# A change to a kernel

A Trainium2 kernel in raw Bass. Each change is traced through the code before it is run; then its result is given, and at the end why.

## The inputs

From the reference program:

~~~python
D_MODEL = 1024
BATCH = 1
SEQ = 512
DEPTH = 1
CHUNK = 64
Q_BLOCK = 128
NORM_EPS = 1e-6
MLA_HEADS = 8
MLA_Q_RANK = 384
MLA_KV_RANK = 256
MLA_NOPE = 64
MLA_ROPE = 32
MLA_QK_DIM = MLA_NOPE + MLA_ROPE
MLA_V = 64
ROPE_THETA = 10000.0
FOX_HEADS = 8
FOX_HEAD_DIM = 64
FOX_WIDTH = FOX_HEADS * FOX_HEAD_DIM
SSM_HEADS = 16
SSM_HEAD_DIM = 64
SSM_INNER = SSM_HEADS * SSM_HEAD_DIM
SSM_GROUPS = 2
SSM_STATE = 128
SSM_CONV = 4
SSM_XBC = SSM_INNER + 2 * SSM_GROUPS * SSM_STATE
D_FF = 2816
FFN_CONV = 3
N_BRANCH = 3
MLA_OUT = MLA_HEADS * MLA_V
MLA_IN = MLA_Q_RANK + MLA_KV_RANK + MLA_ROPE
FOX_IN = 3 * FOX_WIDTH + FOX_HEADS
SSM_IN = SSM_INNER + SSM_XBC + SSM_HEADS
GATE_IN = N_BRANCH * D_MODEL
D_IN = MLA_IN + FOX_IN + SSM_IN + GATE_IN
PLE_DIM = 256
BRANCH_WIDTH = D_MODEL // 2
N_BRANCH_2 = 4
SG_BLOCK = 128
SG_GROUPS = 4
SG_WIDTH = BRANCH_WIDTH
GLA_HEADS = 4
GLA_DK = 64
GLA_DV = BRANCH_WIDTH // GLA_HEADS
GLA_RANK = 16
GLA_TAU = 16.0
ATT_HEADS = 8
ATT_BAND = 9
def setup_inputs(seed=0):
    out = dict(first_inputs(seed))
    for name, value in second_inputs(seed + 1).items():
        if name != "x":
            out[name + "_2"] = value
    return out
def setup_inputs(seed=0):
    import zlib
    import numpy as np
    out = dict(_drawn_inputs(seed))
    spreads = {}
    factors = {'norm_mix_g': 3.041,
     'b_gate': 8.0,
     'mla_q_norm_g': 8.0,
     'mla_kv_norm_g': 8.0,
     'mla_q_gain': 8.0,
     'mla_k_gain': 8.0,
     'fox_q_gain': 8.0,
     'fox_k_gain': 8.0,
     'ssm_conv_b': 22.78,
     'ssm_D': 180.979,
     'ssm_norm_g': 20.242,
     'norm_ffn_g': 3.566,
     'ffn_conv_b': 7.219,
     'sg_ln_g_2': 42.073,
     'sg_ln_b_2': 172.765,
     'gla_b_a_2': 5.881,
     'gla_norm_g_2': 37.459,
     'conv_dw_b_2': 19.132,
     'conv_ln_g_2': 145.233,
     'conv_ln_b_2': 200.0,
     'b_gate_2': 29.6,
     'norm3_g_2': 200.0,
     'b_ple_gate_2': 200.0,
     'norm1_g_2': 2.783,
     'sg_b_2': 29.363,
     'gla_w_a2_2': 3.502,
     'att_rel_bias_2': 24.466,
     'norm2_g_2': 8.0,
     'p_2': 8.0,
     'w_ple_gate_2': 8.0,
     'w_ple_2': 8.0}
    for name, (base, spread) in spreads.items():
        noise = np.random.default_rng([zlib.crc32(name.encode()), seed]).standard_normal(out[name].shape)
        drawn = base * np.exp(spread * noise) if base else spread * noise
        out[name] = __import__('jax').numpy.asarray(drawn.astype(out[name].dtype))
    for name, factor in factors.items():
        out[name] = (out[name] * factor).astype(out[name].dtype)
    return out
~~~

## The kernel

This version passes the check below. Parts that the changes do not touch are left out, as marked.

~~~python
from contextlib import ExitStack
import numpy as np
import concourse.bass as bass
from concourse import mybir
F32 = mybir.dt.float32
F32R = mybir.dt.float32r
I32 = mybir.dt.int32
ALU = mybir.AluOpType
ACT = mybir.ActivationFunctionType
AX = mybir.AxisListType.X
P = 128
EPS = 1e-6
# ... lines 13 to 19 stand in the diff
    KT = DM // P
    ROPE = 32
    NOPE = 64
    DQ = NOPE + ROPE
    HEADS = 8
    HD = 64
    SH = A["ssm_D"].shape[1]
    QR = A["mla_w_uq"].shape[1]
    KVR = A["mla_w_ukv"].shape[1]
    DFF = A["ffn_w_down"].shape[1]
    FT = DFF // P
    FA = FT // 2 + 1
    RING = 3
    SLAB = 256 * KT
    NB = 8
# ... lines 35 to 42 left out
    first, second = ([(n, *x) for x in branch_order(4)] for n in range(2))
# ... lines 44 to 50 left out
    with ExitStack() as ctx:
        def sb(name, shape, dt=F32):
            return ctx.enter_context(nc.sbuf_tensor(name, shape, dt))
        def sem(name):
            return ctx.enter_context(nc.semaphore(name))
        with ExitStack() as again:
            spare_r = again.enter_context(nc.sbuf_tensor("spare_r", [P, NT * DM], F32R))
        X = sb("X", [P, NT, DM])
# ... lines 59 to 69 left out
        WH = sb("WH", [P, RING, SLAB], F32R)
        with ExitStack() as again:
            WL = again.enter_context(nc.sbuf_tensor("WL", [P, RING, SLAB], F32R))
# ... lines 73 to 78 stand in the diff
        ident = sb("ident", [P, P])
        ones = sb("ones", [P, P])
        with ExitStack() as again:
# ... lines 82 to 84 left out
        stat = sb("stat", [P, 64])
# ... lines 86 to 99 left out
        ps = [ctx.enter_context(nc.psum_tensor(f"ps{i}", [P, 512], F32)) for i in range(NB)]
        def split_at(off, *shape):
            return at(off, *shape, area=arena_r)
# ... lines 103 to 119 left out
        def gate_tile(tag, i, c):
            if tag == "G2" and i == 0:
                return at(18432, 4, S)[:, c, :]
            G = gate_places(tag)[0]
# ... lines 124 to 128 left out
        def plain(ap):
            return ap.bitcast(F32)
        def at(off, *shape, area=None):
            n = int(np.prod(shape))
            v = (arena if area is None else area)[:, off:off + n]
            if len(shape) == 1:
                return v
            names = "abcd"[:len(shape)]
            return v.rearrange(f"p ({' '.join(names)}) -> p {' '.join(names)}",
                               **{c: s for c, s in zip(names, shape)})
        def bc(ap, shape):
            return ap.to_broadcast(shape)
        pe_done = sem("pe_done")
        bank_free = [sem(f"bank_free{b}") for b in range(NB)]
        slab_in = [sem(f"slab_in{b}") for b in range(RING)]
        slab_hi = sem("slab_hi")
        slab_lo = sem("slab_lo")
        slab_piece = sem("slab_piece")
        hi_ready = sem("hi_ready")
# ... lines 148 to 160 left out
        ple_in = sem("ple_in")
# ... lines 162 to 174 left out
        xn_ready = sem("xn_ready")
# ... lines 176 to 201 left out
        prod_ready = sem("prod_ready")
# ... lines 203 to 206 left out
        h_ready = sem("h_ready")
# ... lines 208 to 232 left out
        xw_ready = sem("xw_ready")
# ... lines 234 to 239 stand in the diff
        def param(name, ap, n):
            start = place[-1][1] + place[-1][2] if place else 0
            if start // P != (start + n - 1) // P:
# ... lines 243 to 248 stand in the diff
            n = (s // 2 % NT + 1) * P
# ... lines 250 to 300 left out
        HOME, DONE = {}, {}
        slabs = []
        release = []
        stage_slabs = []
        stage_done = []
        XN, JUNK = 16384, 20480
# ... lines 307 to 314 left out
        slab_of = {}
        def use(eng, name):
            eng.wait_ge(pe_done, DONE[name])
            return ps[HOME[name][0]]
        def freed(ins, name):
            ins.then_inc(bank_free[HOME[name][0]], 1)
# ... lines 321 to 330 stand in the diff
        @block.tensor
        def _(pe):
            parts = [0]
            def bank(name, counted=True, pinned=None, hold=False):
                if pinned is None:
                    pinned = ring.pop(0)
                    if not hold:
                        ring.append(pinned)
                HOME[name] = (pinned, uses[pinned])
                if counted:
                    DONE[name] = len(DONE) + 1
                slab_of[name] = len(slabs) - 1
                if uses[pinned]:
                    pe.wait_ge(bank_free[pinned], uses[pinned])
                uses[pinned] += 1
                return ps[pinned]
            ring, uses = list(range(NB)), [0] * NB
            def slab(kt, cols, *pieces):
                i = len(slabs)
# ... lines 350 to 362 stand in the diff
                    for k in range(kt):
                        sl = slice(c0 + c * P, c0 + (c + 1) * P)
                        mm = product(b[:, :], [x[:, k, sl] for x in w], src(k), k == 0, k == kt - 1)
                    mm.then_inc(pe_done, 1)
                    if between is not None and c == tiles // 2 - 1:
                        between()
            def gemm_t(name, w, kt, c0, n, src, half=0):
                for t in range(NT):
                    b = bank((name, t, half))
                    for k in range(kt):
                        mm = product(b[:, 0:n], src(k, t), [x[:, k, c0:c0 + n] for x in w], k == 0, k == kt - 1)
# ... lines 374 to 419 left out
            def gemm_f_by_halves(name, w, tiles, between=None):
                banks = [bank((name, c), counted=False) for c in range(tiles)]
                for half in range(2):
# ... lines 423 to 426 left out
                    cols = slice(half * S // 2, (half + 1) * S // 2)
                    for k in range(KT):
                        normed(k, half)
                        for c in range(tiles):
                            mm = product(banks[c][:, cols], [x[:, k, c * P:(c + 1) * P] for x in w],
                                         [HH[:, k, cols], HL[:, k, cols]], k == 0, k == KT - 1)
                            if half == 1 and k == KT - 1:
                                mm.then_inc(pe_done, 1)
# ... lines 435 to 442 stand in the diff
            def norm_half(half):
                tag, n, _ = norm_now
                pe.wait_ge(xn_ready, NT * n + 2 * half + 2)
                for i in range(KT // 2):
                    b = bank((tag, half, i))
# ... lines 448 to 454 stand in the diff
                    tag, j, pair, t = step_of(tags, step)
# ... lines 456 to 614 left out
            def pe_ssm():
# ... lines 616 to 624 left out
                SS, EB = at(19456, S), at(25088, NT, P)
# ... lines 626 to 746 left out
            def pe_wout(tag, name, need, off):
                mg = pair(off, KT)
                full = A[name][0].rearrange("(k p) n -> p k n", p=P)
                asked = [0]
                def src(k, t):
                    if asked[0] <= k:
                        pe.wait_ge(merged_ready, need - KT + k + 1)
                        asked[0] = k + 1
                    return [m[:, k, t * P:(t + 1) * P] for m in mg]
                for half in range(2):
                    gemm_t_long(tag, full, 512 * half, src, half)
            def pe_down(tag, name, k0, kn, need):
                full = A[name][0].rearrange("(k p) n -> p k n", p=P)
                ht = pair(0, kn)
                asked = [0]
                def src(k, t):
                    if asked[0] <= k:
                        pe.wait_ge(h_ready, need - kn + k + 1)
                        asked[0] = k + 1
                    return [h[:, k, t * P:(t + 1) * P] for h in ht]
                for half in range(2):
                    gemm_t_long(tag, full, 512 * half, src, half, k0, kn)
# ... lines 769 to 903 left out
            def pe_convin():
                for j in range(2):
                    for name, c in (("cg", 4624), ("ca", 4112)):
# ... lines 907 to 909 left out
                        else:
                            gemm_f(name, w, KT, 0, 2, hn, 2 * j)
                        slab_read()
            def column_sums(name, src, nth):
# ... lines 914 to 927 stand in the diff
                def beside(t):
                    if t == 1:
                        norm_half(1)
                    if t == 3:
                        pe.wait_ge(ple_in, 16)
# ... lines 933 to 949 left out
                for t in range(NT):
                    b = bank(("pg", t, 1))
                    for k in range(KT):
                        if t == 0 and k == 4:
                            ws.append(slab(4, 512, full[:, 4:8, 512:1024]))
                        mm = product(b[:, :], hnt(k, t), [x[:, k % 4, :] for x in ws[k // 4]], k == 0, k == KT - 1)
                    mm.then_inc(pe_done, 1)
                slab_read()
            program = {
                "init": lambda: (pe_init(), norm("n1", 0)), "mla": pe_mla,
                "ssm": pe_ssm, "gates1": pe_gates1,
                "wout1": lambda: (pe_wout("wo1", "w_out", 8, 8192), norm("n2", 1)), "ffn1a": lambda: pe_ffn1(0, FA),
# ... lines 962 to 970 stand in the diff
                stage_slabs.append(len(slabs) - 1)
                stage_done.append(len(DONE))
        @block.sync
        def _(sp):
            def parameters():
                sp.wait_ge(rows_zero, 1)
# ... lines 977 to 983 left out
                sp.dma_start(kgr[:, :], A["mla_k_gain"][0, NOPE:DQ].partition_broadcast(P)).then_inc(small_in, 16)
                sp.dma_start(drow[:, :], A["ssm_D"][0].partition_broadcast(P)).then_inc(small_in, 16)
                sp.dma_start(hb[32:32 + HEADS, 0:1], A["fox_b_f"].rearrange("l h -> h l"), allow_slow_non_contiguous=True).then_inc(small_in, 16)
                sp.dma_start(hb[96:96 + SH, 1:2], A["ssm_dt_bias"].rearrange("l h -> h l"), allow_slow_non_contiguous=True).then_inc(small_in, 16)
                sp.dma_start(hb[0:SH, 2:3], A["ssm_A_log"].rearrange("l h -> h l"), allow_slow_non_contiguous=True).then_inc(small_in, 16)
# ... lines 989 to 995 stand in the diff
                        sp.dma_start(X[:, t, :], xr[:, t, :]).then_inc(x_in[t], 16)
                    for ap, start, n in first_params[1:]:
                        sp.dma_start(rows[start % P:start % P + n, start // P, 0:ap.shape[1]], ap)\
# ... lines 999 to 1003 left out
                dst = W[:, i % RING, 0:kt * cols].rearrange("p (k n) -> p k n", k=kt)
# ... lines 1005 to 1121 left out
        def _(act):
            chain = [0]
            roots = [0]
            made = [0]
            def split(upto):
# ... lines 1127 to 1135 stand in the diff
                sl = slice(q * n, q * n + n)
                act.wait_ge(slab_in[j % RING], 16 * loaded(j))
                ins = act.activation(WH[:, j % RING, sl], W[:, j % RING, sl], ACT.Copy)
# ... lines 1139 to 1143 left out
            def result(name):
                split(slab_of[name] + 1)
                return use(act, name)
# ... lines 1147 to 1154 left out
            def act_init():
                xr = A["x"][0].rearrange("(t p) d -> p t d", p=P)
# ... lines 1157 to 1168 stand in the diff
                        b = use(act, (f"n{n + 1}", half, k // 2))
                        act.activation(HH[:, k, cols], b[:, k % 2 * 256:k % 2 * 256 + 256], ACT.Copy,
                                       scale=pcol(gain, k)).then_inc(hi_ready, 1)
                if tag is None:
# ... lines 1173 to 1182 left out
                    for t in range(2, NT):
                        act.wait_ge(x_in[t], 16)
                        square(t, n)
# ... lines 1186 to 1199 stand in the diff
                for now in range(steps + LAG):
# ... lines 1201 to 1426 left out
            def act_only_splits(tag):
                for half in range(2):
                    split(slab_of[tag, 0, half] + 1)
# ... lines 1430 to 1436 left out
                def high(i):
                    act.wait_ge(prod_ready, i + 1)
                    act.activation(hh[:, i - i0, :], p[:, i % 2, :], ACT.Copy).then_inc(hi_ready, 1)
# ... lines 1440 to 1545 left out
            def act_convin():
                G = at(8192, 4, S)
# ... lines 1548 to 1551 left out
            def act_conv_squares():
                y, sq = at(CONV, 4, S), at(18432, 4, S)
                for c in range(4):
                    act.wait_ge(conv_centred, c + 1)
                    act.activation(sq[:, c, :], y[:, c, :], ACT.Square).then_inc(conv_squared, 1)
            def act_conv_out():
                y = at(CONV, 4, S)
                for c in range(4):
# ... lines 1560 to 1582 stand in the diff
                wp = slab_of["pp", 0, 0]
                split(wp)
                for k in range(2):
                    b = use(act, ("pT", k))
                    act.activation(pt[:, k, :], b[:, :], ACT.Copy).then_inc(hi_ready, 1)
# ... lines 1588 to 1614 left out
            program = {
# ... lines 1616 to 1618 left out
                "ffn1a": lambda: act_ffn1(0, FA),
                "down1a": lambda: act_only_splits("dn1a"), "ffn1b": lambda: act_ffn1(FA, FT),
# ... lines 1621 to 1629 stand in the diff
                    program[s]()
# ... lines 1631 to 1633 left out
        def _(dve):
            chain = [0]
            roots = [0]
            made = [0]
            highs = [0]
            def split(upto):
                while made[0] < min(upto + 1, len(slabs)):
# ... lines 1641 to 1649 stand in the diff
                n = slabs[j][0] * slabs[j][1] // 4
                sl = slice(q * n, q * n + n)
# ... lines 1652 to 1661 left out
            def result(name):
                split(slab_of[name] + 1)
                return use(dve, name)
            def copied(name):
                split(slab_of[name] + 1)
                taken(dve, name)
            def high():
                highs[0] += 1
                dve.wait_ge(hi_ready, highs[0])
# ... lines 1671 to 1725 left out
            def scaled(t, nth, dst):
                dve.wait_ge(norm_root, NT * NORMS[nth] + t + 1)
                link(dve.reciprocal(stat[:, t:t + 1], stat[:, t:t + 1]))
                return dve.tensor_scalar(dst, X[:, t, :], stat[:, t:t + 1], None, ALU.mult)
            def dve_norm(n, gain, tag=None):
                def lows(half, k0=0, k1=KT):
                    cols = slice(half * S // 2, (half + 1) * S // 2)
                    for k in range(k0, k1):
# ... lines 1734 to 1741 left out
                            ins.then_inc(norm_low, 1)
# ... lines 1743 to 1749 stand in the diff
                    b = use(dve, "gain")
# ... lines 1751 to 1761 left out
                    lows(1)
# ... lines 1763 to 1779 stand in the diff
                def least(step):
                    tag, j, pair, t = step_of(tags, step)
                    n = (t + 1) * P
                    for s in (2 * j, 2 * j + 1):
# ... lines 1784 to 1787 left out
                        freed(dve.tensor_tensor_reduce(out=weights(p, s), in0=b[:, 0:n],
                                                       in1=mask(tag, 2 * pair + s % 2)[:, S - n:S],
                                                       scale=1.0, scalar=3.0e38, op0=ALU.add, op1=ALU.min,
                                                       accum_out=rowneg[:, s:s + 1]), (tag, "S", s))
# ... lines 1792 to 1809 left out
                    src = backwards(b[:, :]) if tag == "band" else in_tiles(b[:, :])
# ... lines 1811 to 1913 left out
                freed(dve.tensor_scalar(Ka[:, :, :, HD + 1], f, -1.0, None, ALU.mult), "FT")
# ... lines 1915 to 1952 left out
            def dve_ssm():
                raw, acc = at(20480, 2, 516), at(21512, 3, S)
                xt, Bt = at(12288, NT, DM), at(18432, NT, 256)
                SS, EB = at(19456, S), at(25088, NT, P)
# ... lines 1957 to 2021 left out
                M, U = at(23552, 3, 4, P), split_at(25088, S)
# ... lines 2023 to 2165 left out
            def add(tag, t, half):
                b = result((tag, t, half))
                sl = slice(half * 512, (half + 1) * 512)
                freed(dve.tensor_tensor(X[:, t, sl], X[:, t, sl], b[:, :], ALU.add), (tag, t, half))
            def dve_add(tag):
                for half in range(2):
                    for t in range(NT):
                        add(tag, t, half)
# ... lines 2174 to 2372 left out
            def dve_conv_norm():
# ... lines 2374 to 2376 left out
                dve.wait_ge(conv_root_ready, 1)
# ... lines 2378 to 2397 stand in the diff
                th, tl = split_at(0, 2, S), split_at(2 * S, 2, S)
# ... lines 2399 to 2407 left out
                def added(t, half):
                    sl = slice(half * 512, half * 512 + 512)
                    dve.tensor_tensor(X[:, t, sl], X[:, t, sl], g[:, half, t, :], ALU.add).then_inc(ple_added, 1)
# ... lines 2411 to 2427 left out
                for t in range(NT):
# ... lines 2429 to 2437 left out
                    dve.tensor_scalar(X[:, t, :], xf[:, t, :], stat2[:, t:t + 1], None, ALU.mult).then_inc(x_ready, 1)
            program = {
                "init": lambda: (dve_init(), dve_norm(0, "mix_g")), "mla": dve_mla,
                "ssm": dve_ssm, "gates1": dve_gates1, "wout1": lambda: dve_norm(1, "ffn_g", "wo1"),
                "ffn1a": lambda: dve_ffn1(0, FA),
# ... lines 2443 to 2451 stand in the diff
                    program[s]()
                split(stage_slabs[k] + 2)
# ... lines 2454 to 2472 left out
~~~

## The check

Each version is built for the chip and then run in the instruction-level simulator with its race detector on. The run must end, and the outputs must be finite and agree with the reference within bounds. A version can fail by a data race, a semaphore race, a deadlock, NaN or inf, wrong values, a read of memory that it has not written, or a refusal by the build. The simulator fills memory that was never written with NaN and refuses most reads of bytes that still belong to an earlier tile.

## Change 1, to the kernel above

~~~diff
--- before.py
+++ after.py
@@ -13,7 +13,7 @@
 NEG = -1e30
 STOP = None
 STAGES = ["init", "mla", "ssm", "gates1", "wout1", "ffn1a", "down1a", "ffn1b", "down1b",
-          "convin", "band", "sgu", "gla", "gates2", "wout2", "ff2a", "down2a", "ff2b", "down2b", "ple"]
+          "convin", "band", "sgu", "gla", "gates2", "wout2", "ffn2", "ple"]
 def build(nc, A, out):
     S, DM = A["x"].shape[1:]
     NT = S // P
@@ -73,6 +73,9 @@
         W = sb("W", [P, RING, SLAB])
         with ExitStack() as again:
             arena_r = again.enter_context(nc.sbuf_tensor("arena_r", [P, AREA], F32R))
+        with ExitStack() as again:
+            again.enter_context(nc.sbuf_tensor("before_slots", [P, 14336], F32))
+            slots_r = again.enter_context(nc.sbuf_tensor("slots_r", [P, 8192], F32R))
         arena = sb("arena", [P, AREA])
         par = sb("par", [P, 6 * P])
         rows = sb("rows", [P, 6, P])
@@ -234,6 +237,15 @@
         xd_ready = sem("xd_ready")
         ssm_rs = sem("ssm_rs")
         ple_gates_ready = sem("ple_gates_ready")
+        b11_in, b12_in, b21_in, b22_in = sem("b11_in"), sem("b12_in"), sem("b21_in"), sem("b22_in")
+        f1_in = [sem(f"f1_in{j}") for j in range(4)]
+        t1_made, t2_made, t3_made, t4_made = sem("t1_made"), sem("t2_made"), sem("t3_made"), sem("t4_made")
+        part_done = sem("part_done")
+        chain_read = sem("chain_read")
+        squared = sem("squared")
+        s1_made, s2_made, s3_made, s4_made = sem("s1_made"), sem("s2_made"), sem("s3_made"), sem("s4_made")
+        form_hi = sem("form_hi")
+        a_forms, b_forms, c_forms = sem("a_forms"), sem("b_forms"), sem("c_forms")
         rel_dram = nc.dram_tensor("rel_dram", [HEADS, 640], F32, kind="Internal").ap()
         col = {}
         place = []
@@ -243,6 +255,11 @@
                 start = (start // P + 1) * P
             place.append((ap, start, n))
             col[name] = start
+        def win(c0, c1, name="w_in"):
+            return A[name][0, :, c0:c1].rearrange("(k p) n -> p k n", p=P)
+        def xn_at(n, t):
+            off = XN + t * DM if n not in XN_OF else XN_OF[n][t // 2] + t % 2 * DM
+            return at(off, DM)
         def turned(s):
             return s - s % 2 if s // 2 % NT < 2 else s
         def weights(p, s):
@@ -321,10 +338,42 @@
         def taken(eng, name):
             eng.wait_ge(bank_free[HOME[name][0]], HOME[name][1] + 1)
         def loaded(i):
-            return sum(len(slabs[j][2]) for j in range(i % RING, i + 1, RING))
+            return sum(len(slabs[j][2]) for j in range(i % RING, i + 1, RING) if j not in raw_of)
         def scan_slab(i):
             n, kind, cc, j = SCAN_GATES[i][0]
             return slab_of[("G1", kind, n, cc), 2 * j if kind == "g" else 0]
+        CHUNKS, PAIRS, FORMS = 4, 4, 7
+        PARTS = [("P1", 0, "A", "b11", 0, 0), ("P5", 3, "C", "t1", 2, 1), ("P2", 1, "B", "b21", 0, 0),
+                 ("P6", 4, "A", "t2", 0, 1), ("P3", 6, "C", "b22", 0, 1), ("P7", 5, "A", "t3", 2, 1),
+                 ("P4", 2, "A", "t4", 2, 0)]
+        PART_BANKS = {"A": 0, "B": 2, "C": 4}
+        FORM_HI, FORM_LO, RAW_SLOTS, RELU, SQ = 0, 7168, 14336, 22528, 23552
+        XN_OF = {4: (RAW_SLOTS, RAW_SLOTS + 4096)}
+        raw_of, f2_slabs = {}, []
+        def raw_slot(name):
+            if name < RING:
+                return W[:, name, :], WL[:, name, :]
+            off = RAW_SLOTS + 2048 * (name - RING)
+            return at(off, 2048), slots_r[:, off - RAW_SLOTS:off - RAW_SLOTS + 2048]
+        def chunk_slots(c):
+            w = [(f2_slabs[0] + j) % RING for j in range(RING)]
+            if c == 0:
+                return dict(s=(w[0], w[1], w[2], w[0]), b11=3, b12=4, b22=5, b21=6, t3=w[1], t2=w[2], t4=w[0])
+            o = chunk_slots(c - 1)
+            n = dict(s=(o["b11"], o["b12"], o["b21"], o["b11"]), b11=o["b22"], b12=o["t3"], b22=o["t4"], b21=o["t2"],
+                     t3=o["b12"], t2=o["b21"], t4=o["b11"])
+            if c == CHUNKS - 1:
+                n.update(s=(*n["s"][:3], n["s"][1]), t3=n["s"][0], t2=n["s"][2], t4=n["s"][1])
+            return n
+        def slab_before(c, what):
+            slot = chunk_slots(c)[what]
+            j = max(j for j in range(4) if chunk_slots(c)["s"][j] == slot)
+            return release[f2_slabs[11 * c + j]]
+        def part_end(c, name, t=1):
+            return part_done, 14 * c + 2 * [p[0] for p in PARTS].index(name) + t + 1
+        def form(i, first, n, area):
+            off = (FORM_HI if area == "hi" else FORM_LO) + (i % PAIRS) * FORMS * 256 + first * 256
+            return at(off, 256 * n, area=arena_r)
         NORMS = {0: 0, 1: 1, 2: 2, 3: 3, 4: 4, "final": 5}
         SSQ = {0: 0, "ssm": 4, 1: 8, 2: 12, 3: 16, 4: 20, "final": 24}
         block = ctx.enter_context(nc.Block())
@@ -350,13 +399,14 @@
                 slabs.append((kt, cols, pieces))
                 release.append(None)
                 pe.wait_ge(slab_lo, i + 1)
-                return [w[:, i % RING, 0:kt * cols].rearrange("p (k n) -> p k n", k=kt) for w in (WH, WL)]
+                low = WL[:, i % RING, :] if i not in raw_of else raw_slot(raw_of[i])[1]
+                return [w[:, 0:kt * cols].rearrange("p (k n) -> p k n", k=kt) for w in (WH[:, i % RING, :], low)]
             def slab_read():
                 release[-1] = (pe_done, len(DONE))
-            def product(out_, st, mv, first, last):
-                pe.matmul(out_, st[0], mv[0], start=first, stop=False)
-                pe.matmul(out_, st[0], mv[1], start=False, stop=False)
-                return pe.matmul(out_, st[1], mv[0], start=False, stop=last)
+            def product(out_, st, mv, first, last, chained=False):
+                pe.matmul(out_, st[0], mv[0], start=first, stop=False, skip_group_check=chained)
+                pe.matmul(out_, st[0], mv[1], start=False, stop=False, skip_group_check=chained)
+                return pe.matmul(out_, st[1], mv[0], start=False, stop=last, skip_group_check=chained)
             def gemm_f(name, w, kt, c0, tiles, src, n0=0, between=None):
                 for c in range(tiles):
                     b = bank((name, n0 + c))
@@ -435,8 +485,6 @@
                                 DONE[name, c] = len(DONE) + 1
             def pair(off, tiles):
                 return split_at(off, tiles, S), split_at(off + tiles * S, tiles, S)
-            def win(c0, c1, name="w_in"):
-                return A[name][0, :, c0:c1].rearrange("(k p) n -> p k n", p=P)
             def norm(tag, n):
                 norm_now[:] = [tag, n, [0, 0]]
                 norm_half(0)
@@ -448,7 +496,7 @@
                     for k in (2 * i, 2 * i + 1):
                         for t in range(2):
                             tr = pe.transpose(b[:, (k % 2) * 2 * P + t * P:(k % 2) * 2 * P + (t + 1) * P],
-                                              at(XN, NT, DM)[:, 2 * half + t, k * P:(k + 1) * P], ident[:, :])
+                                              xn_at(n, 2 * half + t)[:, k * P:(k + 1) * P], ident[:, :])
                     tr.then_inc(pe_done, 1)
             def scores_by(tags, lhs, rhs, ready):
                 def scores(step):
@@ -914,14 +962,43 @@
                 b = bank(name)
                 pe.wait_ge(conv_added, nth)
                 pe.matmul(b[:, :], ones[:, :], src, start=True, stop=True).then_inc(pe_done, 1)
-            def pe_ff2(i0, i1):
-                for i in range(i0, i1):
-                    w = slab(KT, 256, win(i * 256, i * 256 + 256, "w_ff1_2"))
-                    if i == 0:
-                        gemm_f_by_halves(("f1", i), w, 2)
-                    else:
-                        gemm_f(("f1", i), w, KT, 0, 2, hn)
-                    slab_read()
+            def pe_ffn2():
+                for c in range(CHUNKS):
+                    for j in range(4):
+                        i, n = 4 * c + j, len(slabs)
+                        f2_slabs.append(n)
+                        if c > 0:
+                            raw_of[n] = chunk_slots(c)["s"][j]
+                        w = slab(KT, 256, win(i * 256, i * 256 + 256, "w_ff1_2"))
+                        if i == 0:
+                            gemm_f_by_halves(("f1", i), w, 2)
+                            ring[:] = [6, 7]
+                        else:
+                            gemm_f(("f1", i), w, KT, 0, 2, hn)
+                        slab_read()
+                    part_products(c)
+                ring[:] = list(range(NB))
+            def part_products(c):
+                for m, (name, f, group, source, t0, cols) in enumerate(PARTS):
+                    n = len(slabs)
+                    f2_slabs.append(n)
+                    raw_of[n] = chunk_slots(c)["b12" if source == "t1" else source]
+                    w = slab(PAIRS, 512)
+                    for t in range(2):
+                        if name in ("P1", "P5", "P2"):
+                            b = bank(("dn2", c, group, t), counted=False, pinned=PART_BANKS[group] + t)
+                        else:
+                            pe.wait_ge(chain_read, 8 * c + {"P6": 0, "P3": 2, "P7": 4, "P4": 6}[name] + t + 1)
+                        b = ps[PART_BANKS[group] + t]
+                        for k in range(PAIRS):
+                            if t == 0:
+                                forms = a_forms if f == 0 else b_forms if f <= 3 else c_forms
+                                pe.wait_ge(forms, PAIRS * c + k + 1)
+                            st = [form(k, f, 1, h)[:, t * P:(t + 1) * P] for h in ("hi", "lo")]
+                            mm = product(b[:, :], st, [x[:, k, :] for x in w],
+                                         k == 0 and name in ("P1", "P5", "P2"), k == PAIRS - 1, True)
+                        mm.then_inc(part_done, 1)
+                    release[-1] = part_end(c, name)
             def pe_ple():
                 pt, pin = pair(0, 2), at(24576, NT, 256)
                 full = A["w_ple_gate_2"][0].rearrange("(k p) n -> p k n", p=P)
@@ -962,9 +1039,7 @@
                 "down1a": lambda: pe_down("dn1a", "ffn_w_down", 0, FA, FA), "ffn1b": lambda: pe_ffn1(FA, FT),
                 "down1b": lambda: (pe_down("dn1b", "ffn_w_down", FA, FT - FA, FT), norm("n3", 2)),
                 "convin": pe_convin, "band": pe_band, "sgu": pe_sgu, "gla": pe_gla, "gates2": pe_gates2,
-                "wout2": lambda: (pe_wout("wo2", "w_out_2", 16, 0), norm("n4", 3)), "ff2a": lambda: pe_ff2(0, 8),
-                "down2a": lambda: pe_down("dn2a", "w_ff2_2", 0, 16, FT + 16), "ff2b": lambda: pe_ff2(8, 16),
-                "down2b": lambda: (pe_down("dn2b", "w_ff2_2", 16, 16, FT + 32), norm("n5", 4)), "ple": pe_ple,
+                "wout2": lambda: (pe_wout("wo2", "w_out_2", 16, 0), norm("n4", 3)), "ffn2": lambda: (pe_ffn2(), norm("n5", 4)), "ple": pe_ple,
             }
             for s in stages:
                 program[s]()
@@ -989,7 +1064,46 @@
             sp.wait_ge(rows_zero, 1)
             ap, start, n = first_params[0]
             sp.dma_start(rows[start:start + n, 0, 0:ap.shape[1]], ap).then_inc(gain_in, 16)
+            full2 = A["w_ff2_2"][0].rearrange("(k p) n -> p k n", p=P)
+            def second_weights(c, name, loaded_sem):
+                kh, nh = int(name[1]) - 1, int(name[2]) - 1
+                dst = raw_slot(chunk_slots(c)[name])[0].rearrange("p (k n) -> p k n", k=PAIRS)
+                sp.dma_start(dst, full2[:, 8 * c + kh:8 * c + 8:2, nh * 512:nh * 512 + 512]).then_inc(loaded_sem, 16)
+            def first_weights(c, j):
+                i = 4 * c + j
+                dst = raw_slot(chunk_slots(c)["s"][j])[0].rearrange("p (k n) -> p k n", k=KT)
+                sp.dma_start(dst, win(i * 256, i * 256 + 256, "w_ff1_2")).then_inc(f1_in[j], 16)
+            def chunk_weights(c):
+                if c == 0:
+                    sp.wait_ge(pe_done, DONE["n4", 1, KT // 2 - 1])
+                    second_weights(0, "b11", b11_in)
+                    second_weights(0, "b12", b12_in)
+                    second_weights(0, "b22", b22_in)
+                    second_weights(0, "b21", b21_in)
+                    return
+                sp.wait_ge(*part_end(c - 1, "P1"))
+                first_weights(c, 0)
+                sp.wait_ge(*part_end(c - 1, "P5"))
+                first_weights(c, 1)
+                sp.wait_ge(*part_end(c - 1, "P2"))
+                first_weights(c, 2)
+                sp.wait_ge(*part_end(c - 1, "P6"))
+                second_weights(c, "b21", b21_in)
+                sp.wait_ge(*part_end(c - 1, "P3"))
+                second_weights(c, "b11", b11_in)
+                sp.wait_ge(*part_end(c - 1, "P7"))
+                second_weights(c, "b12", b12_in)
+                sp.wait_ge(*part_end(c - 1, "P4"))
+                second_weights(c, "b22", b22_in)
+                sp.wait_ge(*release[f2_slabs[11 * c + (1 if c == CHUNKS - 1 else 0)]])
+                first_weights(c, 3)
             for i, (kt, cols, pieces) in enumerate(slabs):
+                if i in f2_slabs[3:]:
+                    c, j = divmod(f2_slabs.index(i), 11)
+                    if j == 0 or (c, j) == (0, 4):
+                        chunk_weights(c)
+                    if (c, j) != (0, 3):
+                        continue
                 if i == 1:
                     xr = A["x"][0].rearrange("(t p) d -> p t d", p=P)
                     for t in range(2, NT):
@@ -1127,9 +1241,24 @@
                 while made[0] < min(upto + 1, len(slabs)):
                     j = made[0]
                     n = slabs[j][0] * slabs[j][1]
-                    act.wait_ge(slab_in[j % RING], 16 * loaded(j))
-                    act.activation(WH[:, j % RING, 0:n], W[:, j % RING, 0:n], ACT.Copy).then_inc(slab_hi, 1)
+                    src = W[:, j % RING, :]
+                    if j in raw_of:
+                        c, what = divmod(f2_slabs.index(j), 11)
+                        act.wait_ge(*release[j - RING])
+                        src = raw_slot(raw_of[j])[0]
+                        if what < 4:
+                            act.wait_ge(f1_in[what], 16 * c)
+                        else:
+                            arrived(c, PARTS[what - 4][3])
+                    else:
+                        act.wait_ge(slab_in[j % RING], 16 * loaded(j))
+                    act.activation(WH[:, j % RING, 0:n], src[:, 0:n], ACT.Copy).then_inc(slab_hi, 1)
                     made[0] += 1
+            def arrived(c, source):
+                if source[0] == "b":
+                    act.wait_ge({"b11": b11_in, "b21": b21_in, "b22": b22_in}[source], 16 * (c + 1))
+                else:
+                    act.wait_ge({"t1": t1_made, "t2": t2_made, "t3": t3_made, "t4": t4_made}[source], c + 1)
             def split_piece(j, q):
                 assert made[0] == j
                 n = slabs[j][0] * slabs[j][1] // 4
@@ -1157,12 +1286,18 @@
                 for t in range(2):
                     act.dma_start(X[:, t, :], xr[:, t, :]).then_inc(x_in[t], 16)
             def square(t, nth):
-                act.activation(at(JUNK, NT, DM)[:, t, :], X[:, t, :], ACT.Square, accum_out=stat[:, t:t + 1])\
+                junk = at(JUNK, NT, DM)[:, t, :] if nth != 4 else at(RELU + t % 3 * DM, DM)
+                act.activation(junk, X[:, t, :], ACT.Square, accum_out=stat[:, t:t + 1])\
                     .then_inc(ssq_ready, 1)
                 act.wait_ge(ssq_ready, SSQ[nth] + t + 1)
                 act.activation(stat[:, t:t + 1], stat[:, t:t + 1], ACT.Sqrt, bias=hb[:, 6:7], scale=1.0 / DM)\
                     .then_inc(norm_root, 1)
             def act_norm(n, gain, tag=None):
+                def added(t):
+                    if tag == "ffn2":
+                        taken(act, ("dn2", CHUNKS - 1, "C" if t < 2 else "A", t % 2))
+                    else:
+                        taken(act, (tag, t, 1))
                 def evict(half):
                     cols = slice(half * S // 2, (half + 1) * S // 2)
                     for k in range(KT):
@@ -1186,14 +1321,16 @@
                     split(1)
                     evict(1)
                     return
-                act_only_splits(tag)
+                if tag != "ffn2":
+                    act_only_splits(tag)
                 act.activation(hb[:, 7:8], ones[:, 0:1], ACT.Sqrt)
                 for t in range(NT):
                     if t == NT - 1:
                         evict(0)
-                    taken(act, (tag, t, 1))
+                    added(t)
                     square(t, n)
-                split(slab_of[tag, 0, 1] + 2)
+                if tag != "ffn2":
+                    split(slab_of[tag, 0, 1] + 2)
                 evict(1)
             def attention(tags, first, p, pts, beside_scores=None):
                 steps = len(tags) * STEPS
@@ -1560,23 +1697,41 @@
                     act.wait_ge(conv_scaled, c + 1)
                     act.activation(y[:, c, :], y[:, c, :], ACT.Silu, scale=pcol("cl_g", c),
                                    bias=pcol("cl_b", c)).then_inc(conf_out, 1)
-            def act_ff2(i0, i1):
-                r, hh = at(16384, 3, S), split_at(0, 16, S)
-                if i0 > 0:
-                    act.dma_start(at(24576, NT, 256), A["p_2"][0, 0].rearrange("(t p) d -> p t d", p=P))\
-                        .then_inc(ple_in, 16)
-                def high(n):
-                    taken(act, (("f1", n // 2), n % 2))
-                    act.activation(hh[:, n - 2 * i0, :], r[:, n % 3, :], ACT.Square).then_inc(hi_ready, 1)
-                for n in range(2 * i0, 2 * i1):
-                    b = result((("f1", n // 2), n % 2))
-                    if n >= 3:
-                        act.wait_ge(h_ready, FT + n - 2)
-                    freed(act.activation(r[:, n % 3, :], b[:, :], ACT.Relu), (("f1", n // 2), n % 2))
-                    if n > 2 * i0:
-                        high(n - 1)
-                high(2 * i1 - 1)
+            def act_ffn2():
+                r, raw = at(RELU, 2, S), at(SQ, 8, 256)
+                def relu(i, tile):
+                    b = use(act, (("f1", i), tile))
+                    if i > 0:
+                        act.wait_ge(squared, 2 * (i - 1) + tile + 1)
+                    freed(act.activation(r[:, tile, :], b[:, :], ACT.Relu), (("f1", i), tile))
+                def high(i, first, n):
+                    src = raw[:, 1 + first:1 + first + n, :].rearrange("p a b -> p (a b)")
+                    act.activation(form(i, first, n, "hi"), src, ACT.Copy).then_inc(form_hi, 1)
+                def second_tile(i, n, last):
+                    relu(i, 1)
+                    if not last:
+                        split(n + 2)
+                    act.wait_ge(s1_made, i + 1)
+                    high(i, 1, 3)
+                    if last:
+                        split(n + 2)
+                    act.wait_ge(s4_made, i + 1)
+                    high(i, 4, 3)
+                for c in range(CHUNKS):
+                    for j in range(4):
+                        i, n = 4 * c + j, f2_slabs[11 * c + j]
+                        if j > 0:
+                            second_tile(i - 1, n, False)
+                        split(n + 2)
+                        relu(i, 0)
+                        act.wait_ge(squared, 2 * i + 1)
+                        high(i, 0, 1)
+                    second_tile(4 * c + 3, f2_slabs[11 * c + 4], True)
+                    for m in range(1, 7):
+                        split(f2_slabs[11 * c + 4 + m] + 2)
             def act_ple():
+                act.dma_start(at(24576, NT, 256), A["p_2"][0, 0].rearrange("(t p) d -> p t d", p=P))\
+                    .then_inc(ple_in, 16)
                 act.dma_start(at(2048, DM), A["b_ple_gate_2"][0].partition_broadcast(P)).then_inc(load_in, 16)
                 act.dma_start(at(3072, DM), A["final_g_2"].partition_broadcast(P)).then_inc(load_in, 16)
                 pt, g, pps = split_at(0, 2, S), at(4096, 2, NT, 512), at(8192, NT, 512)
@@ -1621,9 +1776,7 @@
                 "down1b": lambda: act_norm(2, "norm1", "dn1b"), "convin": act_convin, "band": act_band, "sgu": act_sgu,
                 "gla": act_gla, "gates2": act_gates2,
                 "wout2": lambda: act_norm(3, "norm2", "wo2"),
-                "ff2a": lambda: act_ff2(0, 8),
-                "down2a": lambda: act_only_splits("dn2a"), "ff2b": lambda: act_ff2(8, 16),
-                "down2b": lambda: act_norm(4, "norm3", "dn2b"), "ple": act_ple,
+                "ffn2": lambda: (act_ffn2(), act_norm(4, "norm3", "ffn2")), "ple": act_ple,
             }
             for k, s in enumerate(stages):
                 if s in program:
@@ -1641,9 +1794,25 @@
                     j = made[0]
                     n = slabs[j][0] * slabs[j][1]
                     dve.wait_ge(slab_hi, j + 1)
-                    dve.tensor_tensor(WL[:, j % RING, 0:n], W[:, j % RING, 0:n], plain(WH[:, j % RING, 0:n]),
+                    raw, low = W[:, j % RING, :], WL[:, j % RING, :]
+                    if j in raw_of:
+                        raw, low = raw_slot(raw_of[j])
+                        c, what = divmod(f2_slabs.index(j), 11)
+                        if what >= 4:
+                            sums_of(c, PARTS[what - 4][3])
+                    dve.tensor_tensor(low[:, 0:n], raw[:, 0:n], plain(WH[:, j % RING, 0:n]),
                                       ALU.subtract).then_inc(slab_lo, 1)
                     made[0] += 1
+            def sums_of(c, source):
+                if source == "b11":
+                    dve.wait_ge(t2_made, c + 1)
+                    dve.wait_ge(t1_made, c + 1)
+                if source in ("b21", "t2"):
+                    dve.wait_ge(t4_made, c + 1)
+                if source == "b22":
+                    dve.wait_ge(t3_made, c + 1)
+                if source == "t3":
+                    dve.wait_ge(t2_made, c + 1)
             pieces = [0]
             def split_piece(j, q, high_made=False):
                 assert made[0] == j
@@ -1743,7 +1912,7 @@
                         else:
                             freed(ins, name)
                 def made(t):
-                    scaled(t, n, at(XN, NT, DM)[:, t, :]).then_inc(xn_ready, 1)
+                    scaled(t, n, xn_at(n, t)).then_inc(xn_ready, 1)
                 if tag is None:
                     made(0)
                     made(1)
@@ -1763,17 +1932,26 @@
                     return
                 if n == 1:
                     dve.wait_ge(x_again, 16)
-                for t in range(NT):
-                    add(tag, t, 0)
-                for t in range(NT):
-                    add(tag, t, 1)
-                    if 1 <= t < NT - 1:
-                        made(t - 1)
+                if tag == "ffn2":
+                    add_part = dve_ffn2()
+                    for m in (5, 6):
+                        for t in range(2):
+                            add_part(CHUNKS - 1, m, t)
+                            if m == 5:
+                                made(t)
+                else:
+                    for t in range(NT):
+                        add(tag, t, 0)
+                    for t in range(NT):
+                        add(tag, t, 1)
+                        if 1 <= t < NT - 1:
+                            made(t - 1)
                 lows(0, 0, KT // 2)
                 made(NT - 2)
                 lows(0, KT // 2, KT)
                 made(NT - 1)
-                split(slab_of[tag, 0, 1] + 2)
+                if tag != "ffn2":
+                    split(slab_of[tag, 0, 1] + 2)
                 lows(1)
             def attention(tags, first, p, pts, mask, dst, beside_scores=None):
                 steps = len(tags) * STEPS
@@ -2378,20 +2556,107 @@
                 link(dve.reciprocal(rs, rs))
                 for c in range(4):
                     dve.tensor_tensor(y[:, c, :], y[:, c, :], rs, ALU.mult).then_inc(conv_scaled, 1)
-            def dve_ff2(i0, i1):
-                r, p = at(16384, 3, S), at(17920, 2, S)
-                hh, hl = split_at(0, 16, S), split_at(16 * S, 16, S)
-                for n in range(2 * i0, 2 * i1):
-                    copied((("f1", n // 2), n % 2))
-                    if n >= 2:
-                        dve.wait_ge(h_ready, FT + n - 1)
-                    dve.tensor_tensor(p[:, n % 2, :], r[:, n % 3, :], r[:, n % 3, :], ALU.mult)\
-                        .then_inc(prod_ready, 1)
-                    dve.wait_ge(prod_ready, FT + n + 1)
-                    high()
-                    k = n - 2 * i0
-                    dve.tensor_tensor(hl[:, k, :], p[:, n % 2, :], plain(hh[:, k, :]), ALU.subtract)\
-                        .then_inc(h_ready, 1)
+            def dve_ffn2():
+                r, raw = at(RELU, 2, S), at(SQ, 8, 256)
+                def sum3(c):
+                    s = chunk_slots(c)
+                    dve.wait_ge(b22_in, 16 * (c + 1))
+                    dve.wait_ge(b12_in, 16 * (c + 1))
+                    dve.wait_ge(*slab_before(c, "t3"))
+                    dve.tensor_tensor(raw_slot(s["t3"])[0], raw_slot(s["b22"])[0], raw_slot(s["b12"])[0], ALU.subtract)\
+                        .then_inc(t3_made, 1)
+                def sum2(c):
+                    s = chunk_slots(c)
+                    dve.wait_ge(b11_in, 16 * (c + 1))
+                    dve.wait_ge(*slab_before(c, "t2"))
+                    dve.wait_ge(t3_made, c + 1)
+                    dve.tensor_tensor(raw_slot(s["t2"])[0], raw_slot(s["t3"])[0], raw_slot(s["b11"])[0], ALU.add)\
+                        .then_inc(t2_made, 1)
+                def sum1(c):
+                    s = chunk_slots(c)
+                    dve.wait_ge(t3_made, c + 1)
+                    dve.tensor_tensor(raw_slot(s["b12"])[0], raw_slot(s["b12"])[0], raw_slot(s["b11"])[0], ALU.subtract)\
+                        .then_inc(t1_made, 1)
+                def sum4(c):
+                    s = chunk_slots(c)
+                    dve.wait_ge(b21_in, 16 * (c + 1))
+                    dve.wait_ge(*slab_before(c, "t4"))
+                    dve.wait_ge(t2_made, c + 1)
+                    dve.tensor_tensor(raw_slot(s["t4"])[0], raw_slot(s["b21"])[0], raw_slot(s["t2"])[0], ALU.subtract)\
+                        .then_inc(t4_made, 1)
+                def square(i, tile):
+                    taken(dve, (("f1", i), tile))
+                    dst = raw[:, 2 * tile:2 * tile + 2, :]
+                    dst = dst[:, ::-1, :] if tile == 0 else dst
+                    v = r[:, tile, :].rearrange("p (a b) -> p a b", a=2)
+                    dve.tensor_tensor(dst, v, v, ALU.mult).then_inc(squared, 1)
+                    dve.wait_ge(squared, 2 * i + tile + 1)
+                def low(i, first, n, made_ready):
+                    highs2[0] += 1
+                    dve.wait_ge(form_hi, highs2[0])
+                    src = raw[:, 1 + first:1 + first + n, :].rearrange("p a b -> p (a b)")
+                    dve.tensor_tensor(form(i, first, n, "lo"), src, plain(form(i, first, n, "hi")), ALU.subtract)\
+                        .then_inc(made_ready, 1)
+                highs2 = [0]
+                A21, A11, A12, A22, S1, S2, S3, S4 = [raw[:, q, :] for q in range(8)]
+                def first_tile(i):
+                    square(i, 0)
+                    dve.tensor_tensor(S3, A11, A21, ALU.subtract).then_inc(s3_made, 1)
+                    low(i, 0, 1, a_forms)
+                def second_tile(i):
+                    square(i, 1)
+                    dve.tensor_tensor(S1, A21, A22, ALU.add).then_inc(s1_made, 1)
+                    dve.wait_ge(s1_made, i + 1)
+                    dve.tensor_tensor(S2, S1, A11, ALU.subtract).then_inc(s2_made, 1)
+                    dve.wait_ge(s2_made, i + 1)
+                    dve.tensor_tensor(S4, A12, S2, ALU.subtract).then_inc(s4_made, 1)
+                    dve.wait_ge(s3_made, i + 1)
+                    dve.wait_ge(s4_made, i + 1)
+                def add_part(c, m, t):
+                    name, f, group, source, t0, cols = PARTS[m]
+                    sl = slice(512 * cols, 512 * cols + 512)
+                    dve.wait_ge(*part_end(c, name, t))
+                    if name in ("P1", "P5") and c > 0:
+                        taken(dve, ("dn2", c - 1, "B", t))
+                        taken(dve, ("dn2", c - 1, "A", t))
+                    elif name not in ("P1", "P5"):
+                        dve.wait_ge(chain_read, 8 * c + {"P2": 0, "P6": 2, "P3": 4, "P7": 4, "P4": 6}[name] + t + 1)
+                    b = ps[PART_BANKS[group] + t]
+                    ins = dve.tensor_tensor(X[:, t0 + t, sl], X[:, t0 + t, sl], b[:, :], ALU.add)
+                    if name in ("P2", "P3", "P4"):
+                        freed(ins, ("dn2", c, group, t))
+                    else:
+                        ins.then_inc(chain_read, 1)
+                for c in range(CHUNKS):
+                    for j in range(4):
+                        i, n = 4 * c + j, f2_slabs[11 * c + j]
+                        if j > 0:
+                            second_tile(i - 1)
+                            split(n + 2 if j < 2 else f2_slabs[11 * c + 3])
+                            low(i - 1, 1, 3, b_forms)
+                            low(i - 1, 4, 3, c_forms)
+                        else:
+                            split(n + 2)
+                        if j == 2:
+                            sum3(c)
+                        if j == 3:
+                            sum2(c)
+                            sum1(c)
+                            split(n + 1)
+                        first_tile(i)
+                    n = f2_slabs[11 * c + 4]
+                    second_tile(4 * c + 3)
+                    low(4 * c + 3, 1, 3, b_forms)
+                    sum4(c)
+                    split(n + 2)
+                    low(4 * c + 3, 4, 3, c_forms)
+                    for m in range(7):
+                        if m > 0:
+                            split(n + m + 2)
+                        for t in range(2):
+                            if c < CHUNKS - 1 or m < 5:
+                                add_part(c, m, t)
+                return add_part
             def dve_ple():
                 bias, fg = at(2048, DM), at(3072, DM)
                 g, pps, xf = at(4096, 2, NT, 512), at(8192, NT, 512), at(XN, NT, DM)
@@ -2443,9 +2708,7 @@
                 "down1a": lambda: dve_add("dn1a"), "ffn1b": lambda: dve_ffn1(FA, FT),
                 "down1b": lambda: dve_norm(2, "norm1", "dn1b"), "convin": dve_convin, "band": dve_band, "sgu": dve_sgu,
                 "gla": dve_gla, "gates2": dve_gates2, "wout2": lambda: dve_norm(3, "norm2", "wo2"),
-                "ff2a": lambda: dve_ff2(0, 8),
-                "down2a": lambda: dve_add("dn2a"), "ff2b": lambda: dve_ff2(8, 16),
-                "down2b": lambda: dve_norm(4, "norm3", "dn2b"), "ple": dve_ple,
+                "ffn2": lambda: dve_norm(4, "norm3", "ffn2"), "ple": dve_ple,
             }
             for k, s in enumerate(stages):
                 if s in program:
~~~

### Trace

1. Hunks in order.
- STAGES: `ff2a..down2b` become one stage, `ffn2`.
- `before_slots`, `slots_r`: an F32R view of arena columns 14336 to 22528.
- New semaphores: `b11_in..b22_in`, `f1_in`, `t*_made`, `s*_made`, `part_done`, `chain_read`, `squared`, `form_hi`, `a/b/c_forms`.
- `win` and `xn_at` become shared helpers; `loaded` skips slabs in `raw_of`.
- Tables `PARTS`, `PART_BANKS` (A=0, B=2, C=4), `chunk_slots`, `slab_before`, `part_end`, `form`.
- `slab` and `product`: low half from a raw slot; `skip_group_check`.
- PE: `pe_ffn2`, `part_products`. SP: `chunk_weights`.
- ACT: `split`, `arrived`, `square`, `act_norm`, `act_ffn2`; the `p_2` load moves into `act_ple`.
- DVE: `split`, `sums_of`, `dve_norm`, `dve_ffn2`.

2. Does the algebra give the product? `raw` holds A21, A11, A12, A22, S1, S2, S3, S4, and form f is raw 1+f. With T3=B22−B12, T2=T3+B11, T1=B12−B11 and T4=B21−T2, the bank sums are as follows. A holds P1, then P1+P6, then +P7, then +P4. C holds P5, then P5+P3. B holds P2. The adds put P1+P2 in C11, P1+P6+P5+P3 in C12, P1+P6+P7+P5 in C22 and P1+P6+P7+P4 in C21. That is Winograd's scheme with T4's sign flipped. `full2[:, 8*c+kh:8*c+8:2, ...]` takes tiles of one parity, which matches tile 0/1 of each f1 slab. Closed.

3. Slots, writing w0..w2 for the W ring.
- c=0: s=(w0,w1,w2,w0), b11=3, b12=4, b22=5, b21=6, t3=w1, t2=w2, t4=w0.
- c=1: s=(3,4,6,3), b11=5, b12=w1, b22=w0, b21=w2, t3=4, t2=6, t4=3.
- c=2: s=(5,w1,w2,5), b11=w0, b12=4, b22=3, b21=6, t3=w1, t2=w2, t4=5.
- c=3: s=(w0,4,6,4), b11=3, b12=w1, b22=5, b21=w2, t3=w0, t2=6, t4=4.

Each `part_end` wait in `chunk_weights` names the part that last used the slot being loaded: P1 before s0, P5 before s1, P2 before s2, P6 before b21, P3 before b11, P7 before b12, P4 before b22. `slab_before` covers the T sums. Closed.

4. WL is allocated where W then stands, and `slots_r` shares the arena, so a low split destroys its raw source. Can a T sum read a destroyed source? `sums_of` makes b11's split wait for `t1_made` and `t2_made`, that of b21 and t2 for `t4_made`, that of b22 for `t3_made`, and that of t3 for `t2_made`. Closed, as far as these waits can be met.

5. `chain_read` gains 8 per chunk: P1 gives 1 and 2, P5 gives 3 and 4, P6 gives 5 and 6, P7 gives 7 and 8. PE's P6 waits for 8c+t+1, P3 for 8c+2+t+1, P7 for 8c+4+t+1, P4 for 8c+6+t+1. Each therefore follows the evacuation of its bank's previous partial sum. `skip_group_check` goes with the read in mid-group, and the Trainium skill's PSUM page allows a synchronised read of a partial sum. Only P1, P5 and P2 start a group, each in its own bank. Closed.

6. Now the interleaving of ACT and DVE in the first chunk, c=0; write idx k for `f2_slabs[k]`. `split(upto)` runs while `made[0] < min(upto + 1, len(slabs))`, so it includes slab `upto`.
- ACT j=0: `split(n + 2)` reaches idx 2; `relu(0,0)`; `high(0,0,1)`, so `form_hi` is 1.
- ACT j=1: `second_tile(0, idx1, False)`: split reaches idx 3; highs 2 and 3; then `relu(1,0)` and high 4.
- ACT j=2: `second_tile(1, idx2, False)`: split reaches idx 4, which is `PARTS[0]`, source b11. It needs `b11_in` >= 16. SP issues that after the idx 3 load, needing only the finished n4 transposes. Highs 5 and 6, then `relu(2,0)` and high 7.
- ACT j=3: `second_tile(2, idx3, False)`: `relu(2,1)`, then `split(n + 2)` reaches idx 5, before `act.wait_ge(s1_made, i + 1)` and `high(i, 1, 3)`.

7. What does idx 5 wait for? `what` is 5, so `PARTS[1]`, which is `("P5", 3, "C", "t1", 2, 1)`. `arrived(0, "t1")` waits for `t1_made` >= 1. The only increment is in `sum1`. Has DVE reached `sum1(0)` by then?
- DVE j=0: `split` reaches idx 2; `first_tile(0)` takes `form_hi` 1.
- DVE j=1: `second_tile(0)`, lows taking 2 and 3, `first_tile(1)` taking 4.
- DVE j=2: `second_tile(1)`, `split(f2_slabs[3])`, lows taking 5 and 6, `sum3(0)`, `first_tile(2)` taking 7.
- DVE j=3: `second_tile(2)`, `split(f2_slabs[3])` already made, then `low(i - 1, 1, 3, b_forms)`, which waits for `form_hi` >= 8. Only after both lows comes `if j == 3: sum2(c); sum1(c)`.

The eighth `form_hi` increment is ACT's `high(2, 1, 3)`, behind the `t1_made` wait. DVE's `sum1(0)` is behind the `form_hi` wait. Each queue stands on the other.

8. Could idx 5 have been split earlier on ACT, or could another source release either wait? ACT's `made[0]` after j=2 covers idx 4 only, since both calls there ask for idx2+2. `form_hi` is incremented only in `act_ffn2`'s `high`, three per i: 3+3+1 = 7 at this point. `t1_made` is incremented only in `sum1`. The Trainium skill's GPSIMD and PSUM pages give ACT and DVE queues as strict FIFO, so neither engine passes over its wait. SP and PE cannot supply either value. The cycle stands.

9. Remaining places, briefly. For c=3, `xn_at(4, t)` writes slot 3 (b11, P1 done) and slot 5 (b22, P3 done), while t4 is in slot 4 and t3 in w0, so the norm would not touch weights in use. The ACT junk for `nth == 4` ends at 22528+3072 = 25600, the end that EB's `at(25088, NT, P)` already reaches. `p_2` lands at 24576 to 25600 after ACT has waited on that square's `ssq_ready`. Lines 999-1003 of the load loop are left out; the cycle does not rest on them. No data race was found ahead of the cycle.

10. The ranking has one fault, certain on every schedule: in chunk 0 at j=3, ACT waits for `t1_made` >= 1 while DVE waits for `form_hi` >= 8, and each increment lies behind the other's wait. The forecast is a deadlock.

Verdict before the run: it deadlocks (chance of passing: 3 in 100).

### Result

The version deadlocked.

~~~text
DeadlockException: Deadlock detected!
simulate(): machine quiescent with 10 timeline(s) still parked — deadlock:
  Core 0: DVE waits for ACT, ACT waits for DVE.
  Core 0: DVE is stuck at I-16667 (TensorTensor, kernel.py:2598): form_hi (Sem227) is 7 and must be >= 8. ACT I-13163 (Activation, kernel.py:1709) would add 1, but comes 1 instruction after I-13161, where ACT is stuck; 40 more instructions would add to it.
  Core 0: ACT is stuck at I-13161 (Activation, kernel.py:1255): t1_made (Sem216) is 0 and must be >= 1. DVE I-16675 (TensorTensor, kernel.py:2578) would add 1, but comes 4 instructions after I-16667, where DVE is stuck; 3 more instructions would add to it.
  Core 0: PE is stuck at I-8837 (EventSemaphore, just before kernel.py:407): slab_lo (Sem113) is 133 and must be >= 134. DVE I-16679 (TensorTensor, kernel.py:1803) would add 1, but comes 6 instructions after I-16667, where DVE is stuck; 44 more instructions would add to it.
  Core 0: PL is stuck at I-11337 (EventSemaphore): pe_done (Sem100) is 615 and must be >= 643. PE I-9077 (Matmult, kernel.py:409) would add 1, but comes 199 instructions after I-8837, where PE is stuck; 49 more instructions would add
~~~

## Trying a fix

Step 7 found this cycle. The message has ACT at `t1_made` 0 of 1 and DVE at `form_hi` 7 of 8; PE's `slab_lo` 133 of 134 waits behind DVE. The repair must put `sum2` and `sum1` ahead of the two `low` calls at `j == 3`.

~~~diff
--- before.py
+++ after.py
@@ -2634,4 +2634,7 @@
                             second_tile(i - 1)
                             split(n + 2 if j < 2 else f2_slabs[11 * c + 3])
+                            if j == 3:
+                                sum2(c)
+                                sum1(c)
                             low(i - 1, 1, 3, b_forms)
                             low(i - 1, 4, 3, c_forms)
@@ -2641,6 +2644,4 @@
                             sum3(c)
                         if j == 3:
-                            sum2(c)
-                            sum1(c)
                             split(n + 1)
                         first_tile(i)
~~~

`sum2` now waits for loads, for `t3_made` from `j == 2`, and for the slab of `j == 2`, whose products need only banks that ACT freed before its split. So `t1_made` comes without `form_hi` 8, in every chunk. The later splits and chained adds traced through all four chunks show no new cycle. Much code first runs after this point, so a hidden race, an error in the final norm or a value outside the bounds remains the main risk. Chance of passing: 66 in 100.

The patched version passed the check.

The pass confirms that the cycle is gone in all four chunks and that the outputs stay within bounds; the patched version was not run on a chip. The patch cures the order. "The repair must put `sum2` and `sum1` ahead" is too strong: ACT's `split(n + 2)` in `second_tile` could stop one slab sooner there. The low forms of `i == 2` now stand behind both sums in DVE's order.

## Why change 1 failed

The deciding rule is that an in-order engine cannot pass a wait that it has reached. It comes from the code and from the Trainium skill's PSUM page, which gives ScalarE and VectorE queues as strict FIFO. Before the change ACT's `split` waited only for `slab_in`, a load, and never for a sum that DVE computes. On a chip both queues would wait for ever, so the run would hang there too.

The trace in hindsight. The forecast was right, by the real cause. Steps 6, 7 and 8 decided it, and the values they counted are those of the message.

Step 8 has one faulty citation: "The Trainium skill's GPSIMD and PSUM pages give ACT and DVE queues as strict FIFO". The rule for both engines stands on the PSUM page; the GPSIMD page describes the Pool queue and its Q7 cores. The conclusion stands.

The left-out load-loop lines named in step 9 did not carry the verdict. The places of step 9 lie after the deadlock, so the failing run did not reach them; the patched version ran through them and passed.

To carry over. When an in-order engine prepares operands ahead of use and one of them is computed by another engine, check that the wait for it does not stand in front of the instruction which that other engine needs first; count both semaphores at that point.
